# A change to a kernel

A Trainium2 kernel in raw Bass. Each change is traced through the code before it is run; then its result is given, and at the end why.

## The inputs

From the reference program:

~~~python
D_MODEL = 2048
BATCH = 1
SEQ = 256
DEPTH = 1
DEC_BATCH = 1
DEC_SEQ = 64
PAST_LEN = 256
CHUNK = 64
M_HEADS = 8
M_DK = 128
M_DV = 128
F_BIAS = 3.0
A_HEADS = 8
A_KV = 2
A_DH = 128
I_HEADS = 8
I_DH = 64
TOPK_MAX = 256
Q_BLOCK = 128
N_MEM = 256
C_HEADS = 4
C_DH = 256
N_BRANCH = 3
BRANCH_W = 1024
D_FF = 5632
CONV_W = 3
ROPE_THETA = 500000.0
ROPE_FRAC = 4
EPS = 1e-6
NEG = -1e30
IN_SPLITS = (M_HEADS * M_DK, M_HEADS * M_DK, M_HEADS * M_DV, M_HEADS * M_DV, M_HEADS, M_HEADS,
             A_HEADS * A_DH, A_KV * A_DH, A_KV * A_DH, I_HEADS * I_DH, I_DH, I_HEADS,
             C_HEADS * C_DH, N_BRANCH * D_MODEL)
IN_WIDTH = sum(IN_SPLITS)
kernel_name = "hybrid_mlstm_dsa_memxattn_convffn_step"
_drawn_inputs = setup_inputs
def setup_inputs(seed: int = 0) -> dict:
    key = jax.random.key(seed)
    ks = jax.random.split(key, 28)
    f32 = jnp.float32
    def nrm(k, shape, scale=1.0):
        return jax.random.normal(k, shape, f32) * scale
    F2 = 2 * D_FF
    return {
        "x_prompt": nrm(ks[0], (BATCH, SEQ, D_MODEL)),
        "x_sample": nrm(ks[1], (DEC_BATCH, DEC_SEQ, D_MODEL)),
        "mem_prompt": nrm(ks[2], (BATCH, N_MEM, D_MODEL)),
        "cache_dsa_k": nrm(ks[3], (DEPTH, DEC_BATCH, PAST_LEN, A_KV, A_DH)),
        "cache_dsa_v": nrm(ks[4], (DEPTH, DEC_BATCH, PAST_LEN, A_KV, A_DH)),
        "cache_dsa_kidx": nrm(ks[5], (DEPTH, DEC_BATCH, PAST_LEN, I_DH)),
        "state_mlstm_C": nrm(ks[6], (DEPTH, DEC_BATCH, M_HEADS, M_DV, M_DK), M_DK ** -0.5),
        "state_mlstm_n": nrm(ks[7], (DEPTH, DEC_BATCH, M_HEADS, M_DK), M_DK ** -0.5),
        "state_mlstm_m": nrm(ks[8], (DEPTH, DEC_BATCH, M_HEADS)),
        "state_ffn_conv": nrm(ks[9], (DEPTH, DEC_BATCH, CONV_W - 1, F2)),
        "cache_mem_k": nrm(ks[10], (DEPTH, DEC_BATCH, N_MEM, C_HEADS, C_DH)),
        "cache_mem_v": nrm(ks[11], (DEPTH, DEC_BATCH, N_MEM, C_HEADS, C_DH)),
        "g_mix": 1.0 + nrm(ks[12], (DEPTH, D_MODEL), 0.05),
        "w_in": nrm(ks[13], (DEPTH, D_MODEL, IN_WIDTH), D_MODEL ** -0.5),
        "b_igate": nrm(ks[14], (DEPTH, M_HEADS), 0.1),
        "b_fgate": F_BIAS + nrm(ks[15], (DEPTH, M_HEADS), 0.5),
        "w_branch": nrm(ks[16], (DEPTH, N_BRANCH, BRANCH_W, D_MODEL), BRANCH_W ** -0.5),
        "w_out": nrm(ks[17], (DEPTH, D_MODEL, D_MODEL), D_MODEL ** -0.5),
        "g_mem": 1.0 + nrm(ks[18], (DEPTH, D_MODEL), 0.05),
        "w_mem_kv": nrm(ks[19], (DEPTH, D_MODEL, 2 * C_HEADS * C_DH), D_MODEL ** -0.5),
        "g_ffn": 1.0 + nrm(ks[20], (DEPTH, D_MODEL), 0.05),
        "w_up": nrm(ks[21], (DEPTH, D_MODEL, F2), D_MODEL ** -0.5),
        "conv_w": nrm(ks[22], (DEPTH, CONV_W, F2), CONV_W ** -0.5),
        "conv_b": nrm(ks[23], (DEPTH, F2), 0.02),
        "w_down": nrm(ks[24], (DEPTH, D_FF, D_MODEL), D_FF ** -0.5),
        "g_final": 1.0 + nrm(ks[25], (D_MODEL,), 0.05),
    }
def setup_inputs(seed=0):
    import zlib
    import numpy as np
    out = dict(_drawn_inputs(seed))
    spreads = {}
    factors = {'conv_b': 4.487}
    for name, (base, spread) in spreads.items():
        noise = np.random.default_rng([zlib.crc32(name.encode()), seed]).standard_normal(out[name].shape)
        drawn = base * np.exp(spread * noise) if base else spread * noise
        out[name] = __import__('jax').numpy.asarray(drawn.astype(out[name].dtype))
    for name, factor in factors.items():
        out[name] = (out[name] * factor).astype(out[name].dtype)
    return out
~~~

## The kernel

This version passes the check below. Parts that the changes do not touch are left out, as marked.

~~~python
from contextlib import ExitStack, contextmanager
import numpy as np
import concourse.bass as bass
from concourse import mybir
F32 = mybir.dt.float32
F32R = mybir.dt.float32r
ACT = mybir.ActivationFunctionType
ALU = mybir.AluOpType
AX = mybir.AxisListType
ds = bass.ds
P = 128
D = 2048
TP, TS = 256, 64
# ... lines 14 to 16 left out
CH = 64
NCH = T // CH
KT = D // P
MH, AH, IH, CHD = 8, 8, 8, 4
# ... lines 21 to 53 left out
KEYS = P + TP
Y_BATCHES = ((0, 0), (0, 1), (1, 0), (1, 1), (2, 0), (2, 1), (0, 2), (0, 3), (1, 2), (1, 3))
X_0, X_2, X_4, X_E = 0, TP, KEYS, KEYS + CH
X_I = X_E
XW = X_I + CH
# ... lines 59 to 71 left out
CW = C_ADM + KEYS
# ... lines 73 to 76 left out
def shape_tables():
# ... lines 78 to 92 left out
    for o, q0, keys in ((0, 0, P), (P, P, TP)):
        end = ((q0 + np.arange(P)) // CH + 1) * CH
# ... lines 95 to 134 left out
def layer(nc, a, o):
    with ExitStack() as ctx:
# ... lines 137 to 145 left out
        R_W = R_S + 4224
# ... lines 147 to 179 left out
        mnv = wc("mem_inverse_rms_cols", [2])
        warm = wc("sqrt_table", [2])
        pro = Region(wc.off, WE)
        xT = pro("xT", [KT, T])
        xsc = pro("x_scaled", [2, 2, T])
        inv = pro("x_inverse_rms", [T])
        memT = at("memT", R_XN, [KT, NMEM])
        sums_at = Region(R_XN + KT * NMEM * 4, R_BC)
        sq = sums_at("squares", [2, 4, T])
        sq_part = sums_at("square_parts", [4, T])
        sq_sum = sums_at("square_sums", [2, T])
        nvar = sums_at("norm_var", [3, 4])
        diag = sums_at("inverse_diagonal", [T])
        zeros = at("zeros", R_BC, [3, P], F32R)
        mboth = at("mem_hi_lo", R_BA, [2, KT, NMEM], F32R)
        mhi, mlo = mboth[:, 0, :, :], mboth[:, 1, :, :]
        ckT = wc("cache_mem_kT", [2, NMEM])
        cv = wc("cache_mem_v_head", [2, 256])
        cq_all = wc("c_q_features", [2, 2, T + CH])
        cq = cq_all[:, :, :, 0:T]
        c_st = wc("c_stats", [4, 4])
        R_WB = R_W + 29632
        assert wc.off <= R_WB
        wb = Region(R_WB, WE)
        kTp = wb("kT_prompt", [2, TP])
        kTs = wb("kT_sample", [2, SS])
        vnp = wb("v_prompt", [2, 256])
        vns = wb("v_new", [256])
        cvB = wb("cache_v", [2, 256])
        iw = wb("index_weights", [3, IH])
        acol = wb("ig_minus_b_cols", [3, MH])
        msk = wb("mask_bias", [KEYS + SS])
        rb = Region(R_BB, R_K)
        iqT = rb("index_qT", [4, T + CH])
        ki2 = rb("index_kT", [T])
        kis = rb("index_kT_sample", [SS])
        c_p = at("c_probs", rb.off, [3, NMEM])
        rlp = rb("relu_prompt", [2, KEYS])
        c_pT = at("c_probsT", rb.off, [2, T])
        rls = rb("relu_sample", [2, SS])
        xr = rb("gate_rows", [2, XW])
        ra = Region(R_BA, R_BB)
        vraw = ra("vT_raw", [2, T])
        ifw = ra("if_iw_raw", [T])
        fsh = ra("f_shifted", [T])
        rt = ra("rope_swapped", [2, T])
        g_i, g_f, g_1, lf = (ra(n, [T]) for n in ("gate_i", "gate_f", "gate_tmp", "log_f"))
        mrow, arow, zrow = ra("m_rows", [T + CH]), ra("ig_minus_b", [T + CH]), ra("zeros", [T])
        wa = Region(R_W, R_WB)
        a_all = wa("a_features", [2, 4 * TP + 4 * P])
        DE = wa("decays", [2, KEYS])
# ... lines 231 to 237 stand in the diff
        qi = wa("q_inter", [2, P])
        cs = wa("C_state_T", [2, P + 4])
        co = wa("C_out_T", [3, P + 4])
        den, hn, ga = wa("denominator", [8]), wa("h_tokens", [3, P]), wa("h_gated", [TP + P])
        top8 = wb("top8", [3, 8])
        def a_prompt(e, n):
            return a_all[:, e, n * TP:n * TP + TP]
        def a_sample(i, n):
            return a_all[:, i % 2, 4 * TP + n * P:4 * TP + n * P + P]
        def a_stored(h):
            return 64 * (h // 2) + (64 if h % 2 else 16)
        wp = Region(wb.off, WE)
        qp = wp("q_prompt", [2, 2, TP])
        qs = wp("q_sample", [2, 2, TS])
        qsh = wp("q_swapped", [T])
        wq = Region(R_W, R_W + 4 * 4 * T)
        pp = wq("probs_prompt", [2, KEYS])
        ps = wq("probs_sample", [3 * P])
        q_st = wq("q_stats", [3, 5])
        wt = Region(R_W + 2 * 4 * 4 * (T + CH), R_W + 2 * 4 * 4 * (T + CH) + 4 * (2 * KEYS + 3 * P))
        pTp = wt("probsT_prompt", [2, KEYS])
        pTs = wt("probsT_sample", [3 * P])
        wg = Region(R_W, WE)
        mghi = wg("merged_hi", [KT, T], F32R)
        mglo = wg("merged_lo", [KT, T], F32R)
        kg = Region(R_K + C_COS128 * 4, R_S)
        th = kg("gate_tanh", [3, T])
        acc = kg("merged_sum", [T])
        gtmp = wg("merged_tmp", [T])
        hT = at("hT", R_BC, [KT, T])
        h2_all = at("h_square", R_K + C_COS128 * 4, [3 * P])
        h2 = h2_all[:, 0:T]
        hacc = at("h_square_sum", R_K + (C_COS128 + 3 * P) * 4, [3 * P])
        wf = Region(R_W, WE)
        yhi = wf("y_hi", [GT, T], F32R)
        ylo = wf("y_lo", [GT, T], F32R)
        E2 = T + 4
        ext = wf("u_ext", [2, E2])
        cbuf = wf("conv", [2, E2])
        gth = wf("ffn_tanh", [E2])
        ybuf = wf("y", [T])
        fnv = wf("ffn_norm_var", [3, T])
        hg = at("h_scaled", R_BA, [KT, TP])
        hgs = at("h_scaled_sample", R_BA + KT * TP * 4, [KT, TS])
        ytok = at("y_tokens", R_XN, [3, D])
        gates = nc.dram_tensor("gate_scratch", (MH, 2, XW), F32, kind="Internal").ap()
        psum = [ctx.enter_context(nc.psum_tensor(f"bank{n}", [P, 512], F32)) for n in range(8)]
        G, M = psum[0:2], psum[2:8]
        y_banks = M[0:5] + G
        K_BANKS = ((M[4], M[5]), (M[2], M[3]), (M[0],), (M[4], M[5]))
        def sem(name):
# ... lines 289 to 317 left out
        a_dm, a_De, a_s0, a_vn, a_sd, a_tok, a_s1, a_dn, a_hn, a_hT, a_co, a_cn, a_ga, a_hi, a_lo, a_out = (
# ... lines 319 to 335 left out
        def y_store(eng, n):
# ... lines 337 to 339 left out
            if u < 2:
                c = slice(half * (D // 2), (half + 1) * (D // 2))
# ... lines 342 to 433 left out
        def _(pe):
# ... lines 435 to 457 left out
            def k_unit(pl, head, j, un):
                h, l = v_units(whi, pl.slot(j)), v_units(wlo, pl.slot(j))
                for k in range(4):
# ... lines 461 to 465 left out
                    for e in range(2):
                        c = slice(e * P, e * P + P)
# ... lines 468 to 478 left out
            def v_unit(pl, j, un):
                h, l = (w[:, pl.slot(j), :, :].rearrange("p (k four) c -> p k (four c)", four=4) for w in (whi, wlo))
                pe.wait_ge(w_hi, pl.split(j))
                for k in range(2):
                    k_ = 2 * un + k
                    for m in range(2):
                        tok = slice(m * P, m * P + P)
# ... lines 486 to 494 left out
            def mm(out, lhsT, rhs, first=True, last=True):
                return pe.matmul(out, lhsT, rhs, start=first, stop=last)
            def square_sums(n, starts):
                pe.wait_ge(ident_in, 16)
                pe.wait_ge(x_sum if n else t_sum, 1)
                for u, t in enumerate(starts):
                    last = mm(M[n][:, u:u + 1], sq_sum[:, n, t:t + P], K[:, C_ONE:C_ONE + 1])
                last.then_inc(t_tot, 1)
            def inverse_rows(n, width):
                pe.wait_ge(t_dg, n + 1)
                mm(M[n][:, 0:width], K[:, C_ONE:C_ONE + P], diag[:, 0:width]).then_inc(t_row, 1)
            def c_scores(h):
# ... lines 507 to 510 left out
                for t in range(2):
                    for d in range(2):
                        mm(M[1][:, t * NMEM:(t + 1) * NMEM], cq[:, h % 2, d, t * P:t * P + P], kf[:, h, d, :], d == 0, d == 1)
                pe.wait_ge(c_pad, 1)
                for d in range(2):
                    last = mm(M[2][:, 0:NMEM], cq_all[:, h % 2, d, TP:TP + P], ckT[:, d, :], d == 0, d == 1)
# ... lines 517 to 525 left out
            def c_values(h):
# ... lines 527 to 531 left out
                for d in range(2):
                    b = M[3 + d]
                    for m in range(2):
                        mm(b[:, 0:TP], mv[:, h, m, d * P:d * P + P], c_pT[:, m, 0:TP], m == 0, m == 1)
                    for m in range(2):
                        last = mm(b[:, TP:T], cv[:, m, d * P:d * P + P], c_pT[:, m, TP:T], m == 0, m == 1)
# ... lines 538 to 569 left out
            for t in range(9):
                tile_x(pl, t, 2 * t, c0=CH if 1 <= t < 5 else 0)
# ... lines 572 to 587 left out
                if t >= 5:
                    n = t - 5
                    pe.wait_ge(b_rp, n + 2)
                    if n:
                        pe.wait_ge(i_relu, 4 * n)
                    for e in range(2):
                        q = 64 * e
                        mm(M[3 + e][:, 0:P], iqT[q:q + 64, n, 0:P], ki2[q:q + 64, 0:P])
                        mm(M[3 + e][:, P:KEYS], iqT[q:q + 64, n, P:TP], ki2[q:q + 64, 0:TP]).then_inc(i_lg, 1)
                    if n == 0:
                        pe.wait_ge(g_0, 1)
                        pe.wait_ge(i_key, 1)
                    for e in range(2):
                        q, b = 64 * e, M[(5, 0)[e]]
                        mm(b[:, 0:SS], iqT[q:q + 64, n, TP:TP + P], kis[q:q + 64, :]).then_inc(i_lg, 1)
            def head(i, e):
                return place(U_A + 8 * e, T_A + 4 * e, i, 16, 8)
            def a_scores(pl, i, e):
                q, k, v = (a_prompt(e, n) for n in range(3))
                qs_, ks_, vs_ = (a_sample(i, n) for n in range(3))
                pe.wait_ge(a_pad, 1)
                pe.wait_ge(bank_read[pl.bank(1)], pl.bank_read(1))
                pe.wait_ge(bank_read[pl.bank(2)], pl.bank_read(2))
                for s in range(2):
                    turn(M[0][:, s * P:s * P + P], k[:, s * P:s * P + P])
                if e:
                    turn(M[0][:, TP:KEYS], ks_)
                mm(M[2][:, 0:TP], k[:, 0:P], q[:, 0:TP])
                mm(M[2][:, TP:KEYS], k[:, P:TP], q[:, P:TP])
                if e:
                    mm(M[2][:, KEYS:KEYS + P], ks_, qs_)
                for s in range(2):
                    last = turn(M[1][:, s * P:s * P + P], v[:, s * P:s * P + P])
                if e:
                    last = turn(M[1][:, TP:KEYS], vs_)
                last.then_inc(a_s0, 1)
            def a_values(h, e):
                pe.wait_ge(a_sd, h + 1)
                pe.wait_ge(a_vn, h + 1)
                v = (vt[:, 0, 0:P + 1], vt[:, 1, 0:P + 1], vt[:, 2, 0:P + 1])
                out = [M[4][:, u * (P + 1):(u + 1) * (P + 1)] for u in range(3)]
                mm(out[0], SD[:, 0:P], v[0])
                mm(out[1], SD[:, P:TP], v[0], True, False)
                last = mm(out[1], SD[:, TP:KEYS], v[1], False, True)
                if e:
                    pe.wait_ge(a_ds, 96 * (h // 2 + 1))
                    mm(out[2], SD[:, KEYS:KEYS + P], v[2], True, False)
                    mm(out[2], qi[:, 0, :], cs[:, 0, 0:P + 1], False, False)
                    last = mm(out[2], qi[:, 1, :], cs[:, 1, 0:P + 1], False, True)
                last.then_inc(a_tok, 1)
                mm(M[3][:, 0:P + 1], kw[:, 0, :], v[0], True, False)
# ... lines 639 to 645 stand in the diff
                for u in range(3 if h % 2 else 2):
                    last = turn(M[5][:, u * P:u * P + P], hn[:, u, :])
                last.then_inc(a_hT, 1)
            plb = pl
            pl = head(0, 0)
            for t in range(4):
                tile_x(pl, t, 2 * t)
                if t == 0:
                    pe.wait_ge(i_relu, 16)
                    pe.wait_ge(b_iw, 2)
                    pe.wait_ge(g_e, 1)
                    for n in (7, 8):
                        pe.wait_ge(bank_read[plb.bank(n)], plb.bank_read(n))
                    for j in range(2):
                        for u in range(2):
                            turn(M[0][:, u * 256 + j * P:u * 256 + j * P + P], vraw[:, j, u * P:u * P + P])
                        last = turn(M[1][0:TS, j * P:j * P + P], vraw[:, j, TP:T])
                    last.then_inc(b_vx, 1)
            pl, before = head(0, 1), pl
            for t in range(4):
                tile_x(pl, t, 2 * t)
                if t == 0:
                    pe.wait_ge(b_v, 1)
                    a_scores(before, 0, 0)
                if t == 1:
                    a_values(0, 0)
                if t == 2:
                    a_turn(0)
            for i in range(1, MH // 2):
                for e in range(2):
                    pl, before, h = head(i, e), head(i if e else i - 1, 1 - e), i * 2 + (e - 1)
                    for t in range(4):
                        tile_x(pl, t, 2 * t)
                        if t == 0:
                            pe.wait_ge(a_lo, h)
                            pe.wait_ge(a_co, h)
                            a_scores(before, i if e else i - 1, 1 - e)
                        if t == 1:
                            a_values(h, 1 - e)
                        if t == 2:
                            a_turn(h)
            def q_scores(i):
                j = i // 2
                pe.wait_ge(q_rope, 2 * i + 2)
                if i:
                    pe.wait_ge(q_nm, i)
                for e in range(2):
                    q = qp[:, i % 2, e, :]
                    mm(M[e][:, 0:P], q[:, 0:P], kTp[:, j, 0:P])
                    mm(M[e][:, P:KEYS], q[:, P:TP], kTp[:, j, :])
                mm(M[2][:, 0:SS], qs[:, i % 2, :, :].rearrange("p e t -> p (e t)"), kTs[:, j, :]).then_inc(q_sc, 1)
            def q_probsT(i):
                if i:
                    pe.wait_ge(q_lo, i)
                else:
                    pe.wait_ge(a_lo, MH)
                    pe.wait_ge(a_co, MH)
                pe.wait_ge(q_pn, i + 1)
                for e in range(2):
                    for s in range(3):
                        turn(M[3 + e][:, s * P:s * P + P], pp[:, e, s * P:s * P + P])
                for s in range(3):
                    last = turn(M[5][:, s * P:s * P + P], ps[:, s * P:s * P + P])
                last.then_inc(q_pt, 1)
            def q_values(i):
                j = i // 2
                v = slice(j * P, j * P + P)
                pe.wait_ge(q_pT, i + 1)
                for e in range(2):
                    mm(M[3][:, e * TP:e * TP + TP], vnp[:, 0, v], pTp[:, e, 0:TP], True, False)
                    mm(M[3][:, e * TP + P:e * TP + TP], vnp[:, 1, v], pTp[:, e, TP:KEYS], False, True)
                mm(M[4][:, 0:P], cvB[:, 0, v], pTs[:, 0:P], True, False)
                mm(M[4][:, 0:P], cvB[:, 1, v], pTs[:, P:2 * P], False, False)
                mm(M[4][:, 0:P], vns[:, v], pTs[:, 2 * P:3 * P], False, True).then_inc(q_pv, 1)
            pl, before = place(U_Q, T_Q), head(MH // 2 - 1, 1)
            for t in range(AH):
                tile_x(pl, t, 2 * t)
                if t == 0:
                    pe.wait_ge(a_lo, MH - 1)
                    pe.wait_ge(a_co, MH - 1)
                    a_scores(before, MH // 2 - 1, 1)
                elif t == 1:
                    a_values(MH - 1, 1)
                elif t % 2 == 0:
                    if t == 2:
                        a_turn(MH - 1)
                    if t > 2:
                        q_probsT(t // 2 - 2)
                    q_scores(t // 2 - 1)
                elif t > 4:
                    q_values(t // 2 - 2)
            def merge_tiles(pl, stages):
                for n in range(4):
                    for b in range(3):
                        tile_x(pl, 6 * n + b, 9 * n + 2 * b)
                        if n == 0 and stages:
                            for stage, i in stages[b]:
                                stage(i)
                    for m, b in enumerate(BRANCHES):
                        if n == 0 and b == 1 and stages:
                            pe.wait_ge(q_lo, AH // 2)
# ... lines 747 to 760 left out
            def h_sums():
                pe.wait_ge(h_sum, KT + 1)
                mm(M[0][:, 0:T], K[:, C_ONE:C_ONE + P], hacc[:, 0:T]).then_inc(sums, 1)
# ... lines 764 to 808 left out
            for u in range(3):
                mm(M[5][:, u:u + 1], hacc[:, u * P:u * P + P], ones, u == 0, False)
            for u in range(3):
                pe.wait_ge(h_sq, 2 * KT + u)
                last = mm(M[5][:, u:u + 1], h2_all[:, u * P:u * P + P], ones, False, u == 2)
# ... lines 814 to 816 left out
        def _(act):
# ... lines 818 to 915 left out
            def relus(n):
                for e in range(2):
# ... lines 918 to 920 left out
                    act.activation(rlp[:, e, :], M[3 + e][:, 0:KEYS], ACT.Relu, scale=0.125).then_inc(i_relu, 1)
# ... lines 922 to 927 left out
            for t in range(9):
# ... lines 929 to 932 left out
                if 1 <= t < 5:
                    act.copy(iqT[:, t - 1, CH:T], G[b][:, CH:T]).then_inc(bank_read[b], 1)
# ... lines 935 to 960 left out
            def a_exps(h, e):
# ... lines 962 to 964 left out
                if e:
                    act.activation(DEs[:, :], DEs[:, :], ACT.Exp, bias=acol[:, 2, ds(h, 1)])
                    last = act.activation(DEi[:, :, :], DEi[:, :, :], ACT.Exp)
                last.then_inc(a_De, 1)
            def a_tokens(h):
                act.wait_ge(a_s0, h + 1)
                n = 3 if h % 2 else 2
                act.copy(vt[:, 0:n, 0:P], M[1][:, 0:n * P].rearrange("p (s v) -> p s v", s=n)).then_inc(a_vn, 1)
# ... lines 973 to 989 left out
            def read_head(pl, i, t, e, n, func=ACT.Copy, scale=1.0):
# ... lines 991 to 993 left out
                act.activation(a_sample(i, n)[:, e * CH:e * CH + CH], G[b][:, TP:T], func, scale=scale).then_inc(bank_read[b], 1)
            def a_head(i, h, e, lo, stored):
                pl = head(i, e)
                for t in range(4):
                    split(pl, 2 * t, 2 * t + 1)
                    if t == 0:
# ... lines 1000 to 1006 left out
                        else:
                            act.copy(vt[:, :, P], K[:, C_ONE:C_ONE + 3])
# ... lines 1009 to 1033 left out
            def q_exps(i):
                act.wait_ge(q_nm, i + 1)
                for e in range(2):
                    for u, keys in enumerate((slice(0, P), slice(P, KEYS))):
# ... lines 1038 to 1042 left out
            def q_pTs(i):
                act.wait_ge(q_pt, i + 1)
                for e in range(2):
                    act.copy(pTp[:, e, :], M[3 + e][:, 0:KEYS])
# ... lines 1047 to 1106 left out
            def last_square():
                act.wait_ge(h_sum, 2 * KT + 1)
                for u in range(3):
                    act.wait_ge(h_last, u + 1)
                    t = slice(u * P, u * P + X_ROWS[u])
# ... lines 1112 to 1187 left out
        def _(dve):
# ... lines 1189 to 1207 left out
            def rms(which, n, total, v):
                dve.tensor_scalar(v[:, 0, 0:n], total, 1.0 / D, EPS, ALU.mult, ALU.add).then_inc(variances, 1)
# ... lines 1210 to 1216 left out
                own.did(dve.scalar_tensor_tensor(v[:, 2, 0:n], v[:, 1, 0:n], 1.5, v[:, 2, 0:n], ALU.add, ALU.mult))
# ... lines 1218 to 1222 left out
            def square_part(n):
                dve.wait_ge(t_sq, n + 1)
                x = sq[:, n % 2, :, :].rearrange("p k t -> p (k t)")
                own.did(dve.tensor_tensor(x[:, 0:512], x[:, 0:512], x[:, 512:1024], ALU.add))
                own.settle()
                dve.tensor_tensor(sq_part[:, n, 0:NMEM], x[:, 0:NMEM], x[:, NMEM:512], ALU.add).then_inc(t_red, 1)
            def square_sum():
                dve.wait_ge(t_red, 4)
                own.did(dve.tensor_tensor(sq_part[:, 0:2, 0:NMEM], sq_part[:, 0:2, 0:NMEM], sq_part[:, 2:4, 0:NMEM], ALU.add))
                own.settle()
                dve.tensor_tensor(sq_sum[:, 0, 0:NMEM], sq_part[:, 0, 0:NMEM], sq_part[:, 1, 0:NMEM], ALU.add).then_inc(t_sum, 1)
# ... lines 1234 to 1254 left out
            def k_features(h):
# ... lines 1256 to 1265 left out
                for e in range(2):
                    own.did(dve.tensor_tensor(kf[:, h, e, :], kf[:, h, e, :], K_BANKS[h][e][:, 0:NMEM], ALU.add))
# ... lines 1268 to 1283 left out
            for n in range(2):
                dve.wait_ge(w_hi if n else hi_first, 1)
                u = slice(4 * n, 4 * n + 4)
# ... lines 1287 to 1336 left out
            def m_rows():
# ... lines 1338 to 1341 left out
                own.did(dve.tensor_tensor_scan(mrow[0:MH, 0:TP], lf[0:MH, 0:TP], g_i[0:MH, 0:TP], 0.0, ALU.add, ALU.max))
                own.did(dve.tensor_tensor_scan(mrow[0:MH, TP:T], lf[0:MH, TP:T], g_i[0:MH, TP:T], mcol[0:MH, 0:1],
                                               ALU.add, ALU.max))
            parts = ((0, X_0, 0, TP), (1, X_0 + CH, CH, TP), (0, X_2, P, TP), (1, X_2 + CH, P + CH, TP), (0, X_4, TP, T))
            def b_rows():
                for half, x, t0, t1 in parts:
                    own.did(dve.tensor_tensor_scan(xr[0:MH, half, x:x + t1 - t0], lf[0:MH, t0:t1], zrow[0:MH, t0:t1],
                                                   0.0, ALU.add, ALU.add))
                own.settle()
            def a_rows():
                for half, x, t0, t1 in parts:
                    last = dve.tensor_tensor(arow[0:MH, t0:t0 + CH], g_i[0:MH, t0:t0 + CH], xr[0:MH, half, x:x + CH],
# ... lines 1354 to 1357 left out
                own.did(dve.tensor_copy(mrow[0:MH, T:T + CH], mrow[0:MH, TP:T]))
                own.did(dve.tensor_copy(arow[0:MH, T:T + CH], arow[0:MH, TP:T]))
                own.settle()
                dve.sem_inc(g_a, 1)
                for half in range(2):
                    own.did(dve.scalar_tensor_tensor(xr[0:MH, half, X_I:XW], xr[0:MH, 0, X_4:X_E], mcol[0:MH, 0:1],
                                                     mrow[0:MH, TP:T], ALU.add, ALU.subtract))
# ... lines 1365 to 1370 left out
            score = [msk[0:P, 0:P], msk[0:P, P:KEYS], msk[0:TS, KEYS:KEYS + SS]]
            def accs(n):
                for e in range(2):
                    h = 2 * n + e
                    dve.wait_ge(i_relu, 4 * n + e + 1)
                    for u, keys in enumerate((slice(0, P), slice(P, KEYS))):
# ... lines 1377 to 1379 left out
                        else:
                            dve.wait_ge(i_acc, 6 * n + 2 * e + u - (1 if e else 3))
                            dve.scalar_tensor_tensor(score[u], rlp[:, e, keys], w, score[u],
                                                     ALU.mult, ALU.add).then_inc(i_acc, 1)
                for e in range(2):
# ... lines 1385 to 1389 left out
                    else:
                        dve.wait_ge(i_acc, 6 * n + 5 if e else 6 * n)
                        dve.scalar_tensor_tensor(score[2], rls[0:TS, e, :], w, score[2],
                                                 ALU.mult, ALU.add).then_inc(i_acc, 1)
# ... lines 1394 to 1400 left out
            for t in range(9):
# ... lines 1402 to 1415 left out
                if 2 <= t < 6:
                    n = t - 2
                    dve.wait_ge(bank_read[pl.bank(n + 1)], pl.bank_read(n + 1))
                    swap(n + 1, [rt[:, (n + 1) % 2, CH:T]], [iqT[:, n, CH:T]], SWAP64)
# ... lines 1420 to 1425 left out
                if t == 5:
                    dve.wait_ge(b_gx, 1)
                    dve.tensor_scalar(iw[:, 0:2, :], M[2][:, 0:64].rearrange("p (u c) -> p u c", u=2)[:, :, 16:24],
                                      IH ** -0.5, None, ALU.mult)
                    own.did(dve.tensor_scalar(iw[0:TS, 2, :], M[2][0:TS, 80:88], IH ** -0.5, None, ALU.mult))
                    own.settle()
                    dve.sem_inc(b_iw, 1)
                    x_rows()
                if t == 6:
                    dve.wait_ge(b_gx, 2)
                    dve.tensor_copy(acol[:, 0:2, :], M[1][:, 0:2 * MH].rearrange("p (u c) -> p u c", u=2))
                    m2 = M[1][:, 2 * MH:3 * MH].rearrange("p (i e) -> p i e", e=2)
                    a2 = acol[:, 2, :].rearrange("p (i e) -> p i e", e=2)
                    dve.tensor_copy(a2[0:64, :, 1:2], m2[0:64, :, 0:1])
                    dve.tensor_copy(a2[64:P, :, 1:2], m2[64:P, :, 1:2]).then_inc(b_iw, 1)
                if 6 <= t < 8:
                    j = t - 6
                    r = rt[0:32, (j + 5) % 2, :]
                    dve.wait_ge(bank_read[pl.bank(j + 5)], pl.bank_read(j + 5))
                    swap(j + 5, [r[:, 0:TP], r[:, TP:T]], [kTp[0:32, j, :], kTs[0:32, j, PAST:SS]], SWAP128)
                if t >= 7:
                    read_tile(pl, t, 2 * t + 1, vraw[:, t - 7, :])
                if t >= 5:
                    accs(t - 5)
            def select(*us):
                for u in us:
                    own.did(dve.max(top8[0:P if u < 2 else TS, u, :], score[u]))
                own.settle()
                dve.sem_inc(dve_passed, 1)
                for u in us:
                    own.did(dve.match_replace(score[u], top8[0:P if u < 2 else TS, u, :], score[u], TAKEN))
                own.settle()
            def a_mask(i, e):
                tri = K[:, C_TRI:C_TRI + P]
                dve.wait_ge(a_de[e], i * 32 + 32)
                dve.tensor_tensor(DE[:, e, 0:P], DE[:, e, 0:P], tri, ALU.add)
                last = dve.tensor_tensor(DE[:, e, X_2:X_4], DE[:, e, X_2:X_4], tri, ALU.add)
                if e:
                    dve.wait_ge(a_pad, 1)
                    dve.wait_ge(a_ds, 96 * (i + 1))
                    last = dve.tensor_tensor(DEs[:, :], DEs[:, :], tri2[:, :], ALU.add)
                last.then_inc(a_dm, 1)
            def a_decay(h, e):
                dve.wait_ge(a_s0, h + 1)
                dve.wait_ge(a_De, h + 1)
                dve.tensor_tensor(SD[:, 0:KEYS], M[2][:, 0:KEYS], DE[:, e, 0:KEYS], ALU.mult)
                for s in range(2):
                    c = (X_2 - 1, X_4 - 1)[s]
                    last = dve.tensor_scalar(kw[:, s, :], M[0][:, s * P:s * P + P], DE[:, e, c:c + 1], None, ALU.mult)
                if e:
                    dve.tensor_tensor(SD[:, KEYS:KEYS + P], M[2][:, KEYS:KEYS + P], DEs[:, :], ALU.mult)
# ... lines 1477 to 1483 stand in the diff
                n = 3 if e else 2
                dve.wait_ge(a_tok, h + 1)
                d = M[4][:, 0:n * (P + 1)].rearrange("p (u c) -> p u c", u=n)[:, :, P:P + 1].rearrange("p u o -> p (u o)")
                own.did(dve.scalar_tensor_tensor(den[:, 0:n], d, -1.0, ecol[:, 0:n, ds(h, 1)].rearrange("p u o -> p (u o)"),
                                                 ALU.mult, ALU.max))
                own.settle()
                own.did(dve.tensor_tensor(den[:, 0:n], den[:, 0:n], d, ALU.max))
                own.settle()
                dve.reciprocal(den[:, 4:4 + n], den[:, 0:n]).then_inc(a_dn, 1)
                if e:
                    dve.wait_ge(a_s1, h + 1)
                    dve.wait_ge(a_co, h + 1)
                    if stored is not None:
# ... lines 1497 to 1503 stand in the diff
                last = dve.scalar_tensor_tensor(ga[:, 0:TP], a_prompt(e, 3), 1.0, M[5][:, 0:TP], ALU.add, ALU.mult)
                if e:
                    last = dve.scalar_tensor_tensor(ga[:, TP:TP + P], a_sample(h // 2, 3), 1.0, M[5][:, TP:KEYS], ALU.add, ALU.mult)
                last.then_inc(a_ga, 1)
            def a_los(h):
                dve.wait_ge(a_hi, h + 1)
                last = dve.scalar_tensor_tensor(blo[0][:, h, 0:TP], ga[:, 0:TP], 0.5, f32(bhi[0][:, h, 0:TP]), ALU.mult, ALU.subtract)
                if h % 2:
                    last = dve.scalar_tensor_tensor(blo[0][:, h - 1:h + 1, TP:T], ga[:, TP:TP + P].rearrange("p (e t) -> p e t", e=2), 0.5,
                                                    f32(bhi[0][:, h - 1:h + 1, TP:T]), ALU.mult, ALU.subtract)
                last.then_inc(a_lo, 1)
            def a_head(pl, i, h, e, rounds, stored):
                before = None if isinstance(h, int) and h == 0 else h - 1
                for t in range(4):
                    split(pl, 2 * t, 2 * t + 1)
                    if t == 0 and before is not None:
                        a_decay(before, 1 - e)
                    if t == 1:
                        dve.wait_ge(w_used, pl.through(3))
                        dve.tensor_scalar(a_prompt(e, 1), G[pl.bank(1)][:, 0:TP], P ** -0.5, None, ALU.mult)
                        dve.tensor_scalar(a_sample(i, 1)[:, e * CH:e * CH + CH], G[pl.bank(1)][:, TP:T], P ** -0.5, None, ALU.mult)\
                           .then_inc(bank_read[pl.bank(1)], 1)
                    if t == 2:
                        a_mask(i, e)
                        if before is not None:
                            a_combine(before, 1 - e, stored)
                    if t == 3 and before is not None:
                        a_gated(before, 1 - e)
                        a_los(before)
                    if rounds[t]:
                        select(*rounds[t])
            def head(i, e):
                return place(U_A + 8 * e, T_A + 4 * e, i, 16, 8)
            kv_stored(dve)
            dve.wait_ge(i_acc, 6 * 4)
            own.did(dve.tensor_tensor(msk[:, 0:KEYS], msk[:, 0:KEYS], K[:, C_ADM:C_ADM + KEYS], ALU.add))
            own.settle()
            assert (TOPK_P // 8, TOPK_S // 8) == (MH, MH + 2)
            every = (0, 1, 2)
            a_head(head(0, 0), 0, 0, 0, ((), every, (2,), (2,)), None)
            a_head(head(0, 1), 0, 1, 1, ((), every, (), ()), None)
            for i in range(1, MH // 2):
                for e in range(2):
                    h = i * 2 + e
                    a_head(head(i, e), i, h, e, ((), every, (), ()), a_stored(h - 2))
            for u in range(3):
                own.did(dve.tensor_scalar(score[u], score[u], -2e38, NEG, ALU.is_gt, ALU.mult))
            own.settle()
            own.did(dve.memset(ps[:, SS:3 * P], 0.0))
            own.did(dve.tensor_copy(msk[0:CH, 0:P], K[0:CH, C_ADM:C_ADM + P]))
            own.did(dve.tensor_copy(msk[64:P, KEYS:KEYS + SS], msk[0:64, KEYS:KEYS + SS]))
            own.settle()
            def q_masked(i):
                dve.wait_ge(q_sc, i + 1)
                for e in range(2):
                    dve.scalar_tensor_tensor(pp[:, e, :], M[e][:, 0:KEYS], P ** -0.5, msk[:, 0:KEYS], ALU.mult, ALU.add)
                own.did(dve.scalar_tensor_tensor(ps[:, 0:SS], M[2][:, 0:SS], P ** -0.5, msk[:, KEYS:KEYS + SS], ALU.mult, ALU.add))
                own.settle()
                dve.tensor_reduce(q_st[:, 0, 0:2], pp[:, :, 0:P], AX.X, ALU.max)
                dve.tensor_reduce(q_st[:, 0, 2:4], pp[:, :, P:KEYS], AX.X, ALU.max)
# ... lines 1564 to 1566 left out
            def q_probs(i):
# ... lines 1568 to 1570 left out
                for e in range(2):
                    for u, keys in enumerate((slice(0, P), slice(P, KEYS))):
# ... lines 1573 to 1603 left out
            def merge_tiles(i, stages):
                pl = place(U_G, T_G, i, 36, 24)
                for n in range(4):
# ... lines 1607 to 1611 left out
                    for m, b in enumerate(BRANCHES):
# ... lines 1613 to 1620 left out
                        dve.scalar_tensor_tensor(gtmp[:, :] if m else acc[:, :], th[:, b, :], 1.0, G[bank][:, 0:T],
                                                 ALU.add, ALU.mult).then_inc(bank_read[bank], 1)
                        dve.wait_ge(bank_read[bank], pl.bank_read(t))
                        if m:
                            add = dve.tensor_tensor(acc[:, :], acc[:, :], gtmp[:, :], ALU.add)
                            if m == 1:
                                own.did(add)
                                own.settle()
                            else:
                                add.then_inc(m_sum, 1)
# ... lines 1631 to 1638 left out
            def add_h(pl, e, k, j=None):
                dve.wait_ge(w_used, pl.through(2 * e + 1 if j is None else j))
                b = pl.bank(e)
                dve.tensor_tensor(hT[:, k, :], hT[:, k, :], G[b][:, 0:T], ALU.add).then_inc(bank_read[b], 1)
            def add_square(squared, summed):
                dve.wait_ge(h_sq, squared)
                dve.wait_ge(h_sum, summed)
                dve.tensor_tensor(hacc[:, 0:T], hacc[:, 0:T], h2, ALU.add).then_inc(h_sum, 1)
# ... lines 1647 to 1666 left out
            def taps(e, pair, col, pl):
# ... lines 1668 to 1675 left out
                own.did(dve.scalar_tensor_tensor(c, ext[:, e, 1:T + 3], ccols[:, 1, ds(col, 1)], c, ALU.mult, ALU.add))
                own.settle()
                dve.scalar_tensor_tensor(c, ext[:, e, 0:T + 2], ccols[:, 0, ds(col, 1)], c, ALU.mult, ALU.add)\
                   .then_inc(f_conv, 1)
            def silu(pair):
                dve.wait_ge(f_th, pair + 1)
                own.did(dve.scalar_tensor_tensor(gth[:, 0:T + 2], gth[:, 0:T + 2], 1.0, cbuf[:, 0, 0:T + 2],
                                                 ALU.add, ALU.mult))
# ... lines 1684 to 1746 left out
            for u in range(3):
                t = slice(u * P, u * P + X_ROWS[u])
                dve.tensor_tensor(hT[:, KT - 1, t], hT[:, KT - 1, t], G[b][:, t], ALU.add).then_inc(h_last, 1)
# ... lines 1750 to 1765 left out
        def _(pool):
# ... lines 1767 to 1783 left out
            def x_square_part(c):
                pool.wait_ge(t_sq, c + 5)
                x = sq[:, c % 2, :, :].rearrange("p k t -> p (k t)")
                pool.tensor_tensor(x[:, 0:2 * T], x[:, 0:2 * T], x[:, 2 * T:4 * T], ALU.add).then_inc(p_own, 1)
# ... lines 1788 to 1790 left out
                pool.tensor_tensor(sq_part[:, c % 2, :], x[:, 0:T], x[:, T:2 * T], ALU.add).then_inc(x_red, 1)
                pool.wait_ge(x_red, c + 1)
                if c:
                    out = sq_sum[:, 1, :] if c == 3 else sq_part[:, c % 2, :]
                    pool.tensor_tensor(out, sq_part[:, 0, :], sq_part[:, 1, :], ALU.add).then_inc(x_sum if c == 3 else p_own, 1)
# ... lines 1796 to 1806 left out
            pool.memset(cq_all[:, :, :, T:T + CH], 0.0).then_inc(c_pad, 1)
# ... lines 1808 to 1824 left out
            pool.memset(iqT[:, :, T:T + CH], 0.0)
            pool.memset(iqT[:, :, 0:CH], 0.0).then_inc(g_0, 1)
            pool.wait_ge(tables_in, 16)
            cos64, sin64 = K[:, C_COS64:C_COS64 + T], K[:, C_SIN64:C_SIN64 + T]
            cos128, sin128 = K[0:32, C_COS128:C_COS128 + T], K[0:32, C_SIN128:C_SIN128 + T]
            def rope(n, swapped, parts, cos, sin, done):
                own = 2 * n + 2
                pool.tensor_tensor(swapped, swapped, sin, ALU.mult).then_inc(r_own, 1)
                for x, lo, hi in parts:
                    last = pool.tensor_tensor(x, x, cos[:, lo:hi], ALU.mult)
                last.then_inc(r_own, 1)
                pool.wait_ge(r_own, own)
                for x, lo, hi in parts:
                    last = pool.tensor_tensor(x, x, swapped[:, lo:hi], ALU.add)
                last.then_inc(done, 1)
            pool.wait_ge(b_sw, 1)
            rope(0, rt[:, 0, :], [(ki2[:, :], 0, T)], cos64, sin64, b_rp)
            pool.wait_ge(b_rp, 1)
            pool.tensor_copy(kis[:, PAST:SS], ki2[:, TP:T]).then_inc(i_key, 1)
            for n in range(4):
                pool.wait_ge(b_sw, n + 2)
                rope(n + 1, rt[:, (n + 1) % 2, CH:T], [(iqT[:, n, CH:T], 0, T - CH)], cos64[:, CH:T], sin64[:, CH:T], b_rp)
            pool.wait_ge(g_X, 1)
            pool.dma_start(gates[:, :, :], xr[0:MH, :, :]).then_inc(g_xo, 16)
            pool.dma_start(o["p_m"][0].rearrange("o h -> h o"), mrow[0:MH, TP - 1:TP]).then_inc(g_mo, 16)
            pool.dma_start(o["s_m"][0].rearrange("o h -> h o"), mrow[0:MH, T - 1:T]).then_inc(g_mo, 16)
            for j in range(2):
                pool.wait_ge(b_sw, j + 6)
                r = rt[0:32, (j + 5) % 2, :]
                rope(j + 5, r, [(kTp[0:32, j, :], 0, TP), (kTs[0:32, j, PAST:SS], TP, T)], cos128, sin128, b_rp)
            def store(dst_p, dst_s, src_p, src_s, done):
                pool.dma_start(dst_p.rearrange("(u p) n -> p u n", p=P), src_p).then_inc(done, 16)
                pool.dma_start(dst_s, src_s).then_inc(done, 16)
            def a_load(h, e):
                for half in range(2):
                    pool.dma_start(DE[half * 64:half * 64 + 64, e, :],
                                   gates[ds(h, 1), half, 0:KEYS].broadcast_to([64, KEYS])).then_inc(a_de[e], 16)
            def pair_load(h):
                for e in range(2):
                    r = slice(e * CH, e * CH + CH)
                    pool.dma_start(DEs[r, r], gates[ds(h + e, 1), 0, X_4:X_E].broadcast_to([CH, CH])).then_inc(a_ds, 16)
                    pool.dma_start(DEi[:, e, :], gates[ds(h + e, 1), 0, X_I:XW].broadcast_to([P, CH])).then_inc(a_ds, 16)
                    pool.dma_start(cs[:, e, 0:P + 1], a["C_state_T"][h + e]).then_inc(a_ds, 16)
            def a_store(h):
                wait(a_co, h + 1)
                pool.dma_start(o["p_C"][h], co[:, 0, 0:P + 1]).then_inc(a_out, 16)
            def pair_store(i):
                a_store(i * 2 + 1)
                wait(a_cn, i + 1)
                wait(a_tok, i * 2 + 2)
                for n in range(2):
                    pool.dma_start(o["s_C"][i * 2 + n], co[:, 1 + n, 0:P + 1]).then_inc(a_out, 16)
            kv_stored(pool)
# ... lines 1878 to 1884 stand in the diff
            pool.memset(tri2[0:64, CH:P], NEG)
            pool.memset(DEs[:, :], 0.0).then_inc(a_pad, 1)
            pool.wait_ge(a_pad, 1)
            pool.wait_ge(g_xo, 16)
            for e in range(2):
                a_load(e, e)
            pair_load(0)
            pool.wait_ge(b_v, 1)
            store(o["p_v"][0, 0].rearrange("t j d -> t (j d)"), o["s_v"][0, 0].rearrange("t j d -> t (j d)"),
                  vnp[:, :, :], vns[0:TS, :], b_vo)
            pool.wait_ge(b_rp, 7)
            pool.dma_start(o["p_k"], kTp[:, :, :]).then_inc(b_kio, 16)
            pool.dma_start(o["s_k"], kTs[:, :, PAST:SS]).then_inc(b_kio, 16)
            pool.dma_start(o["kidx"], ki2[0:64, :]).then_inc(b_kio, 16)
            with pool.Fori(0, MH // 2 - 1) as i:
                a_store(i * 2)
                a_load(i * 2 + 2, 0)
                pair_store(i)
                a_load(i * 2 + 3, 1)
                pair_load(i * 2 + 2)
            a_store(MH - 2)
            for t in range(AH):
                i, e = t // 2, t % 2
                if t == 2:
                    pair_store(MH // 2 - 1)
                pool.wait_ge(q_sw, t + 1)
                rope(7 + t, qsh[0:32, :], [(qp[0:32, i % 2, e, :], 0, TP), (qs[0:32, i % 2, e, :], TP, T)],
                     cos128, sin128, q_rope)
            pool.wait_ge(f_us, 2 * FT + 1)
            pool.dma_start(o["conv"], ustate[:, :, :].rearrange("p j f -> p (j f)")).then_inc(u_out, 16)
OUTS = {"y_prompt": (1, TP, D), "y_sample": (P, D // 2), "p_k": (P, 2, TP), "p_v": (1, 1, TP, 2, 128), "kidx": (64, T),
        "p_C": (MH, P, P + 1), "p_m": (1, 1, MH), "conv": (P, 8 * FT),
        "p_mem_k": (CHD, P, 2 * NMEM), "p_mem_v": (CHD, P, 2 * 256), "s_k": (P, 2, TS), "s_v": (1, 1, TS, 2, 128),
        "s_C": (MH, P, P + 1), "s_m": (1, 1, MH)}
def column_tiles(w, starts):
    x = np.stack([w[:, c:c + P] for c in starts]).reshape(len(starts), 2, UK, P, P)
    return x.transpose(0, 1, 3, 2, 4).reshape(2 * len(starts), P, UK * P)
def row_tiles(w):
    k, n = w.shape[0] // P, w.shape[1]
    return w.reshape(k, P, n).transpose(1, 0, 2).reshape(P, k * n)
def lay_out(x):
    w_in = x["w_in"][0]
    small_tile = np.zeros((D, P), np.float32)
    small_tile[:, 0:16] = w_in[:, O_IF:O_IF + 16]
    small_tile[:, 16:24] = w_in[:, O_IKW + 64:O_IKW + 72]
    small_tile[:, 64:P] = w_in[:, O_IKW:O_IKW + 64]
    wide = np.concatenate([w_in, small_tile], axis=1)
    starts = [O_CQ + n * P for n in range(2 * CHD)] + [WIN]
    starts += [c + n * P for c, m in ((O_IQ, 4), (O_AK, 2), (O_AV, 2)) for n in range(m)]
    starts += [h * P + c for h in range(MH) for c in (O_MQ, O_MK, O_MV, O_MO)]
    starts += [O_AQ + n * P for n in range(AH)]
# ... lines 1936 to 1983 left out
~~~

## The check

Each version is built for the chip and then run in the instruction-level simulator with its race detector on. The run must end, and the outputs must be finite and agree with the reference within bounds. A version can fail by a data race, a semaphore race, a deadlock, NaN or inf, wrong values, a read of memory that it has not written, or a refusal by the build. The simulator fills memory that was never written with NaN and refuses most reads of bytes that still belong to an earlier tile.

## Change 1, to the kernel above

~~~diff
--- before.py
+++ after.py
@@ -231,7 +231,7 @@
         DEs = wa("decays_sample", [P])
         DEi = wa("decays_inter", [2, CH])
         kw = wa("k_weighted", [2, P])
-        kws = wa("k_weighted_sample", [2, P])
+        kws = wa("k_weighted_sample", [P])
         tri2 = wa("pair_mask", [P])
         vt = wa("v_tokens", [3, P + 4])
         SD = wa("scores_decayed", [KEYS + P])
@@ -639,7 +639,8 @@
                 last = mm(M[3][:, 0:P + 1], kw[:, 1, :], v[1], False, True)
                 if e:
                     for n in range(2):
-                        last = mm(M[3][:, (n + 1) * (P + 1):(n + 2) * (P + 1)], kws[:, n, :], v[2])
+                        r = slice(n * CH, n * CH + CH)
+                        last = mm((M[3][:, P + 1:2 * P + 2], M[0][:, 0:P + 1])[n], kws[r, :], vt[r, 2, 0:P + 1])
                 last.then_inc(a_s1, 1)
             def a_turn(h):
                 pe.wait_ge(a_hn, h + 1)
@@ -1477,7 +1478,7 @@
                     q = a_sample(h // 2, 0)
                     for n in range(2):
                         r = slice(n * CH, n * CH + CH)
-                        dve.tensor_scalar(kws[r, n, :], M[0][r, TP:KEYS], DEs[r, n * CH + CH - 1:n * CH + CH], None, ALU.mult)
+                        dve.tensor_scalar(kws[r, :], M[0][r, TP:KEYS], DEs[r, n * CH + CH - 1:n * CH + CH], None, ALU.mult)
                         last = dve.tensor_tensor(qi[:, n, r], q[:, r], DEi[:, n, :], ALU.mult)
                 last.then_inc(a_sd, 1)
             def a_combine(h, e, stored):
@@ -1497,7 +1498,7 @@
                         dve.wait_ge(a_out, stored)
                     for n in range(2):
                         last = dve.scalar_tensor_tensor(co[:, 1 + n, 0:P + 1], cs[:, n, 0:P + 1], DEi[:, n, CH - 1:CH],
-                                                        M[3][:, (n + 1) * (P + 1):(n + 2) * (P + 1)], ALU.mult, ALU.add)
+                                                        (M[3][:, P + 1:2 * P + 2], M[0][:, 0:P + 1])[n], ALU.mult, ALU.add)
                     last.then_inc(a_cn, 1)
             def a_gated(h, e):
                 dve.wait_ge(a_hT, h + 1)
@@ -1878,7 +1879,6 @@
             pool.wait_ge(c_lo, 2 * CHD + 2)
             pool.memset(vns[:, :], 0.0)
             pool.memset(qi[:, :, :], 0.0)
-            pool.memset(kws[:, :, :], 0.0)
             pool.wait_ge(ident_in, 16)
             pool.tensor_copy(tri2[:, :], K[:, C_TRI:C_TRI + P]).then_inc(a_tri, 1)
             pool.wait_ge(a_tri, 1)
~~~

### Trace

1. Hunks in order.
   - `kws` shrinks from [2, P] to [P], so later `wa` names move down 512 bytes.
   - PE `a_values`, e=1: the two state matmuls contract 64 rows each. n=0 goes to M[3] columns 129:258, n=1 to M[0] columns 0:129.
   - DVE `a_decay`: both halves of `kws` are written under one index.
   - DVE `a_combine`: the n=1 operand is read from M[0].
   - Pool: the memset of `kws` goes.

2. Are the new operands legal? `kws[r, :]` and `vt[r, 2, 0:P + 1]` both start at partition 0 or 64, with K=64, M=128, N=129. The output is 516 bytes, inside one bank. `iqT[q:q + 64, ...]` against `ki2[q:q + 64, ...]` has the same shape. Each `scalar_tensor_tensor` still has a single PSUM tensor input. Legal.

3. Do two row tiles meet in one bank? The Trainium skill's PSUM page says different row tiles may not write one bank at the same time. Rows 0:64 write M[3] and rows 64:128 write M[0], so the banks differ. The earlier full-row matmuls into M[3] share rows 0:64 with n=0. No conflict.

4. Are the values the same? Formerly `kws[:, n, :]` was zero outside rows r, so a sum over 128 rows equalled a sum over r. `kws[r, :]` by `vt[r, 2]` gives that sum. Column P of `vt` holds ones. `start=True` in M[3] clears bits only after the prompt group has closed, and M[0] gets its own start.

5. Is any `kws` byte read unwritten? The loop writes rows 0:64 and then 64:128, all 128 columns, before `a_sd`, and PE waits `a_sd, h + 1`. The memset is therefore unneeded. The later `a_pad` increment and its waits remain.

6. Space and overlays: `a_all` 12288, `DE` to 15360, `DEs` 15872, `DEi` 16384, `kw` 17408, `kws` 17920, `tri2` 18432, `vt` 20016. The `wt` overlay covers 12288 to 16896, so it never reaches the moved names. Addresses stay multiples of 4.

7. Does the n=1 write run over transposes DVE still needs? DVE reads M[0] for `kw` and `kws` before `last.then_inc(a_sd)`, in strict FIFO on one engine, and PE waits `a_sd`. Ordered.

8. Is M[0] refilled before `a_combine` has read it? First odd head, h=1: the next user is `a_scores(before, 1, 0)` for head 2, behind `pe.wait_ge(a_lo, h)` with h=2. DVE issues `a_los(1)` after `a_combine(1, ...)`, so a_lo=2 covers the read. Heads 3 and 5 run alike: head 4 waits 4, and head 6 waits `MH - 1`... 

9. Correction to step 8: in the loop i=3, e=1, h=6, so head 6 waits a_lo 6, which covers head 5. `MH - 1` = 7 belongs to head 7. The conclusion for heads 1, 3 and 5 holds.

10. Last odd head, h=7, in the Q stage. PE at t=1 runs `a_values(7, 1)` and writes M[0]. At t=2 it runs `a_turn(7)` and then `q_scores(0)`, whose first matmul is `mm(M[e][:, 0:P], ...)` with e=0, a start into M[0]. What holds that until DVE has read M[0] in `a_combine(7)`? `q_scores(0)` waits only `q_rope` 2. `a_turn` waits `a_hn` 8, which belongs to the denominator chain: `a_dn` is raised before DVE waits `a_s1` and `a_co` and reads M[3] and M[0]. The later wait on a_lo = MH sits in `q_probsT(0)`, at t=4. Previously the last M[0] readers were covered by `a_sd`; the diff adds a later reader and no wait.

11. Could `q_rope` carry the order? It follows `q_sw` 1 and 2. The DVE lines of the Q stage are left out, so the place of those swaps against `a_combine(7)` is unseen. Pool runs ropes 0 and 1 before `pair_store(MH // 2 - 1)`, which waits `a_cn`, so rope 1 asks for no `a_cn`. No printed line makes the read precede the overwrite.

12. Other engines: ACT's `a_vn` copy reads M[1], and `a_co` orders M[3] before DVE reads there. M[0] has no ACT reader in the printed attention lines.

13. Weighing: arithmetic, space and initialization close. The open place is the last pair's read of M[0] by DVE against the write of M[0] by `q_scores(0)`. The likely failure is a race on that bank, unless the unseen swap order covers it.

Verdict before the run: it fails with a data race (chance of passing: 42 in 100).

### Result

The version failed with a data race.

~~~text
PsumBankConflict: PSUM bank conflict (core 0): PE WRITE(bank2) and the earlier DVE READ(bank2) both use PSUM bank 2, partitions 0-31, and nothing orders them: the earlier instruction is DVE instruction #532 and engine PE is only synchronized with DVE instructions through #530.
Prior Instruction I-14087 : DVE TensorScalarPtr out=[dt.float32@C_out_T_125_set+264:[[396, 128], [1, 129]]] in=[dt.float32@C_state_T_124_set+132:[[264, 128], [1, 129]], dt.float32@decays_inter_117_set+127:[[128, 128], [1, 1]], dt.float32@bank2_set:[[512, 128], [1, 129]]] op0=AluOpType.mult reverse0=False op1=AluOpType.add reverse1=False apply_transpose=False is_tensor_scalar_addr=False is_scalar_tensor_tensor=True is_tensor_tensor_scan=False negate_second_output=False  update:S[a_C_sample]++1
Current Instruction I-5136 :  PE Matmult wait:S[q_roped]>=2 out=[dt.float32@bank2_set:[[512, 128], [1, 128]]] in=[dt.float32@kT_prompt_87_set:[[512, 128], [1, 128]], dt.float32@q_prompt_130_set:[[1024, 128], [1, 128]]] start_tensor_calc=True stop_tensor_calc=True tile_size=(128, 128) tile_position=(0, 0) 
~~~

## Trying a fix

Step 10 found this: bank2 is `M[0]`, DVE #532 is the n=1 read in `a_combine(7)`, updating `a_C_sample`, and PE's write behind `q_roped` 2 is `q_scores(0)`. PE knows DVE only through #530. `q_scores(0)` needs a wait for the fourth `a_cn`.

~~~diff
--- before.py
+++ after.py
@@ -691,4 +691,6 @@
                 if i:
                     pe.wait_ge(q_nm, i)
+                else:
+                    pe.wait_ge(a_cn, MH // 2)
                 for e in range(2):
                     q = qp[:, i % 2, e, :]
~~~

`a_cn` rises once per odd head, on the n=1 read itself, so 4 covers head 7; earlier pairs are held by `a_lo`. Deadlock looks unlikely: `a_turn(7)` already waits for the chain behind `a_dn`, and the remaining waits of `a_combine(7)`, on `a_s1`, `a_co` and `a_out`, need no later PE work. The remaining risk is a second fault hidden behind this one, such as the values of the split row groups. Chance of passing: 90 in 100.

The patched version passed the check.

The run confirms that the wait on `a_cn` orders `q_scores(0)` behind the read of `M[0]`, that no deadlock follows, and that the split row groups give right values in the simulator; the patched version was not run on a chip. The patch cures the fault and keeps all of the change. It gives up the overlap of the first query scores with the tail of `a_combine(7)`. That `a_turn(7)` waits behind `a_dn`, and that `a_co` needs no later PE work, rests on left-out ACT lines; the place of `a_combine(7)` among DVE's Q-stage work is left out too.

## Why change 1 failed

In the passing kernel DVE's last read of `M[0]` before `q_scores(0)` was in `a_decay`, before `a_sd`, which PE awaits in `a_values`. Both state sums sat in `M[3]`, which PE, after head 7, next writes in `q_probsT(0)`, once `a_lo` has reached `MH`.

The Trainium skill's PSUM page says an overlapping TensorE write and VectorE read on one bank and quadrant raise `PSUM_COLLISION`, and the read may be wrong. A chip is exposed too, whenever timing lets them meet.

The trace in hindsight. The forecast was right, by the true cause. Step 10 decided it.

Step 8 is false at "head 6 waits `MH - 1`": for i=3, e=1, h is 6, so head 6 waits 6, and 7 belongs to head 7. Step 9 put this right. The byte addresses of step 6 and the waits of the earlier heads recount correctly.

Step 11 rested on left-out swap lines; the result settles that the wait on `q_rope` does not order the read before the write. Step 10's reading of `a_hn` also leans on left-out ACT lines. The pass of the patched version supports the closed doubts on legality, values and the dropped memset in the simulator.

To carry over. When a matmul result moves to another PSUM bank and its reader comes later than that bank's old readers, follow the bank to its next writer at every stage boundary, and check that a wait, direct or through a chain of waits, orders that write after the new read; a wait that covers the loop's heads may not cover the last one.
